# A change to a kernel

A Trainium2 kernel in raw Bass. Each change is traced through the code before it is run; then its result is given, and at the end why.

## The inputs

From the reference program:

~~~python
D_MODEL = 1024
BATCH = 1
SEQ = 512
DEPTH = 1
D_INNER = 2 * D_MODEL
SSD_HEAD_DIM = 64
SSD_HEADS = D_INNER // SSD_HEAD_DIM
SSD_GROUPS = 4
SSD_HEADS_PER_GROUP = SSD_HEADS // SSD_GROUPS
SSD_STATE = 128
CONV_WIDTH = 4
CHUNK = 128
XBC_WIDTH = D_INNER + 2 * SSD_GROUPS * SSD_STATE
DT_MIN = 0.001
DT_MAX = 0.1
POOL_WINDOWS = (2, 4, 8, 16)
POOL_GROUPS = len(POOL_WINDOWS)
POOL_WIDTH = D_MODEL
POOL_GROUP_WIDTH = POOL_WIDTH // POOL_GROUPS
N_BRANCHES = 2
D_FF = 4 * D_MODEL
N_MOD = 6
NORM_EPS = 1e-5
IN_SPLITS = (D_INNER,
             D_INNER + XBC_WIDTH,
             D_INNER + XBC_WIDTH + SSD_HEADS,
             D_INNER + XBC_WIDTH + SSD_HEADS + POOL_WIDTH)
IN_COLS = IN_SPLITS[-1] + N_BRANCHES * D_MODEL
ML_H = 4
ML_HD = D_MODEL // 8
ML_W = ML_H * ML_HD
ML_CONV = 4
ML_CHUNK = 64
ATT_H = 8
ATT_KV = 2
ATT_HD = 64
ATT_W = ATT_H * ATT_HD
WINDOW = 128
ATT_BLOCK = WINDOW
ROPE_THETA = 10000.0
MIX_W = ML_W + ATT_W
D_FF_2 = 2816
FFN_CONV = 3
def setup_inputs(seed=0):
    out = dict(first_inputs(seed))
    for name, value in second_inputs(seed + 1).items():
        if name != "x":
            out[name + "_2"] = value
    return out
def setup_inputs(seed=0):
    import zlib
    import numpy as np
    out = dict(_drawn_inputs(seed))
    spreads = {}
    factors = {'b_ada': 2.996,
     'conv_b': 8.0,
     'd_skip': 3.982,
     'ssd_norm_w': 3.702,
     'pre_mix_g_2': 4.133,
     'ml_conv_b_2': 64.0,
     'ml_i_b_2': 200.0,
     'ml_norm_g_2': 7.549,
     'attn_sinks_2': 4.611,
     'attn_norm_g_2': 4.135,
     'post_mix_g_2': 3.939,
     'pre_ffn_g_2': 2.952,
     'ffn_conv_b_2': 7.444,
     'post_ffn_g_2': 3.82}
    for name, (base, spread) in spreads.items():
        noise = np.random.default_rng([zlib.crc32(name.encode()), seed]).standard_normal(out[name].shape)
        drawn = base * np.exp(spread * noise) if base else spread * noise
        out[name] = __import__('jax').numpy.asarray(drawn.astype(out[name].dtype))
    for name, factor in factors.items():
        out[name] = (out[name] * factor).astype(out[name].dtype)
    return out
~~~

## The kernel

This version passes the check below. Parts that the changes do not touch are left out, as marked.

~~~python
from contextlib import ExitStack
import numpy as np
import concourse.bass as bass
from concourse import mybir
F32 = mybir.dt.float32
F32R = mybir.dt.float32r
ALU = mybir.AluOpType
ACT = mybir.ActivationFunctionType
AX_X = mybir.AxisListType.X
P = 128
D_MODEL = 1024
SEQ = 512
KD = D_MODEL // P
# ... lines 14 to 51 left out
class Unit:
    def __init__(self, name, weight, k0, kn, segs, act, ak0=0, token_major=False, first=True, last=True, tag=None,
# ... lines 54 to 56 left out
        self.cols = sum(w + pad for _, w, pad in segs)
# ... lines 58 to 62 left out
def plan_units():
# ... lines 64 to 103 left out
    for n, x in enumerate(u):
        if not x.first:
            job -= x.n_jobs
        x.n, x.job0 = n, job
# ... lines 108 to 116 left out
CONSTS = [("ident", P), ("tri", P), ("ones", P), ("band", 2 * P), ("cos", TC * 32), ("sin", TC * 32),
# ... lines 118 to 124 left out
PARAM_AT, N_PARAM = offsets(PARAMS)
CONST_AT, N_CONST = offsets(CONSTS)
def constants():
# ... lines 128 to 132 left out
    put("ident", p == f)
    put("tri", p <= f)
    put("ones", np.ones((P, P)))
# ... lines 136 to 164 left out
def by_rank(steps, rank):
    steps.sort(key=lambda s: rank.index(s[0]) if s[0] in rank else len(rank))
def plan_steps(units):
    before, mid, end = ({u.n: [] for u in units} for _ in range(3))
# ... lines 169 to 173 left out
    def slot(s):
        return (mid, end)[s % 2][s // 2]
    def square_sums(norm, units_of):
        for pair, n in enumerate(units_of[:-1]):
# ... lines 178 to 184 left out
    end[find("X1")] += [("seg_rows", 0)]
    mid[find("BC")] += [("seg_fill", 0)]
    for g in range(GROUPS):
        for t in range(4):
            slot(2 * find("X1", g) + t).append(("xs_turn", (g, t)))
        end[find("BC", g)] += [("silu", g)]
# ... lines 191 to 199 left out
    for n, t in enumerate(WINDOW_ORDER):
        slot(2 * at["U"][0] + 3 + n).append(("window", t))
    slot(2 * at["U"][0] + 3 + KD).append(("window_last", 0))
    for pair in range(3):
        (mid[at["OUT"][pair + 1]] if pair < 2 else end[at["OUT"][2]]).append(("sumsq", (1, pair)))
        (mid[at["DN"][10 + 2 * pair]] if pair < 2 else end[at["DN"][13]]).append(("sumsq", (2, pair)))
    mid[at["QA0"][0]] += [("rope_k", 0)]
    end[at["GA"][0]] += [("rope_q", 0), ("rope_q", 1), ("ml_gates", 0)]
    mid[at["QK"][0]] += [("ml_scan", 0)]
    end[at["QK"][0]] += [("rope_q", 2), ("rope_q", 3), ("ml_exp", 0)]
# ... lines 210 to 225 left out
    end[at["O1"][0]] += [("heads", 0)]
# ... lines 227 to 229 left out
    end[wo] += [all_sums(3)[-1]]
    mid[wo + 1] += [("sumsq", (4, 0))]
    end[wo + 1] += [("sum3", 0), ("norm", 3)]
    mid[wo + 2] += [("sumsq", (4, 1))]
    end[wo + 2] += [("sumsq", (4, 2))]
    for pair in range(3):
        (mid[at["FD"][10 + 2 * pair]] if pair < 2 else end[at["FD"][13]]).append(("sumsq", (6, pair)))
    last = []
    ada_due = (at["UP"][0], at["FU"][0])
    for p, n in enumerate(ada_slots(at)):
        mid[n].append(("ada_piece", p))
        if p + 2 < 80:
            end[n].append(("ada_load", p + 2))
        if p % 8 == 7:
            (end[n] if n + 1 in ada_due else mid[n + 1]).append(("ada_sum", p // 8 + 2))
    rank = ["silu", "b_turn", "ssd_out", "ssd_scores", "xs_turn", "ssd_turn", "rope_q", "ml_columns", "att_turn", "att_out",
            "att_scores", "k_turn", "att_join", "ml_out", "ml_scores"]
    for steps in (*mid.values(), *end.values()):
        by_rank(steps, rank)
    end[at["OUT"][3]].append(("cross", 1))
    end[at["DN"][15]].append(("cross", 2))
    end[at["WO"][3]].append(("cross", 5))
    end[at["FD"][15]].append(("cross", 6))
    order = [s for u in units for s in before[u.n] + mid[u.n] + end[u.n]] + last
    return before, mid, end, last, order
BANKS_OF = {"ada_sum": "B", "dt_turn": "A", "dt_sums": "A", "seg_rows": "A", "b_turn": "A", "ssd_scores": "ABC",
            "ssd_out": "DBC", "ssd_turn": "A", "rope_k": "A", "rope_q": "A", "ml_columns": "AD", "k_turn": "A",
            "att_scores": "BC", "att_turn": "BC", "att_out": "D", "ml_scores": "BC", "ml_out": "DBACAC",
            "att_join": "A", "cross": "CADB", "sum3": "D"}
SPREAD = (1, 2, 3, 4, 6)
def sum_stage(i):
    return i, KD // 2 - 1 if i in SPREAD else 0
def build(nc, stream, w_ada, w_ada2, x_in, params_in, consts_in, out):
    units = plan_units()
    before, mid, end, last, order = plan_steps(units)
    bank_use, used = {}, {b: 0 for b in "ABCD"}
    for stage in before[0][:4] + [("ada_sum", 1), ("ada_sum", 0)] + [s for s in order if s not in before[0][:4]]:
# ... lines 267 to 272 left out
        elif stage == ("cross", 5):
# ... lines 274 to 282 left out
    conv_at = {(u.n, t): 2 * i + t for i, u in enumerate(conv_units) for t in range(2)}
# ... lines 284 to 286 left out
    with ExitStack() as ctx:
        def alloc(stack, name, shape, dt=F32):
            return stack.enter_context(nc.sbuf_tensor(name, [P] + list(shape), dt))
# ... lines 290 to 304 left out
        tmp = alloc(ctx, "tmp", [4, SEQ])
        small = alloc(ctx, "small", [64])
        rstd = alloc(ctx, "rstd", [SEQ])
# ... lines 308 to 356 left out
        with ExitStack() as s7:
            s7.enter_context(nc.sbuf_tensor("skip7", [P, 2 * G2_HALF * SEQ + SEQ], F32))
            ysum = alloc(s7, "ysum", [KD, SEQ])
        main = [ctx.enter_context(nc.psum_tensor(f"main{i}", [P, SEQ], F32)) for i in range(4)]
        aux = {b: ctx.enter_context(nc.psum_tensor(f"aux{b}", [P, SEQ], F32)) for b in "ABCD"}
        def sem(name):
            return ctx.enter_context(nc.semaphore(name))
        main_full = [sem(f"main_full{i}") for i in range(4)]
        main_free = [sem(f"main_free{i}") for i in range(4)]
# ... lines 366 to 370 left out
        (par_in, x_in_sem, hi_done, lo_done, unit_done, dve_chain, act_chain, pool_chain, ada_used, conv_a,
         conv_d, conv_t, conv_s, turned, x_ready, ysum_ready, norm_sq, norm_use, norm_add, norm_rt, norm_tmp,
# ... lines 373 to 380 left out
         y_half, z_mul, x_pool, sq_z) = [
            sem(n) for n in (
                "par_in x_in_sem hi_done lo_done unit_done dve_chain act_chain pool_chain ada_used conv_a conv_d "
                "conv_t conv_s turned x_ready ysum_ready norm_sq norm_use norm_add norm_rt norm_tmp norm_hi norm_lo "
# ... lines 385 to 391 left out
                "y_half z_mul x_pool sq_z "
# ... lines 393 to 406 left out
        ident, tri, ones = cc("ident"), cc("tri"), cc("ones")
# ... lines 408 to 422 left out
                c = 2 * u.tag + t
                return mw_half[:, 4 * c:4 * c + 4], mb_half[:, c:c + 1]
            g = u.tag[0]
            c = 4 * g + 2 * u.tag[1] + t if u.name in ("X0", "X1") else 16 + 4 * t + g
            return cw_half[:, 4 * c:4 * c + 4], cb_half[:, c:c + 1]
        def mod_at(s):
            return mod[:, KD * s:KD * (s + 1)]
        acts = {"h": (h_hi, h_lo), "yT": (yt_hi, yt_lo), "pool": (p_hi, p_lo), "pv": (v_hi, v_lo),
                "mixed": (p_hi, p_lo), "hidden": (f_hi, f_lo), "hidden2": (g_hi, g_lo)}
        NORMS = [("x", 0, 0, "h"), ("x", 1, 3, "h"), ("x", 2, 6, "h"), ("x", None, None, "x"),
                 ("ysum", 3, None, "add"), ("x", 4, 9, "h"), ("ysum", 5, None, "add")]
        eps_both, weight_both, nothing = small[:, 20:21], small[:, 24:32], small[:, 36:52]
        NORM_EPS_OF = [pc("eps1"), pc("eps1"), eps_both, pc("eps1"), pc("eps2"), pc("eps2"), pc("eps2")]
        X_AT = [0, 8, 24, 24, None, 40, None]
        Y_AT = {4: 8, 6: 24}
        split_norms = [n for n, v in enumerate(NORMS) if v[3] == "h"]
# ... lines 439 to 444 stand in the diff
        def chunk(c):
            return slice(P * c, P * (c + 1))
        def sweep_slot(h, k):
            return aux["CDA"[k % 3]][:, 0:SEQ // 2] if h else tmp[:, 2 + k % 2, half_cols[(k // 2) % 2]]
        def low_made(i, h, k):
            if h:
                return norm_lo, KD * (ORDER[i] + 1) + k + 1
            if i == 5:
                return lo_half, KD + k + 1
            return (lo_pool if k % 2 else lo_half), KD // 2 * (i - 1) + k // 2 + 1
        def crossed(sem_a, sem_b, i, h, k):
            return (sem_a, KD * ORDER[i] + k + 1) if h == 0 else (sem_b, KD * (ORDER[i] + 1) + k + 1)
# ... lines 457 to 463 stand in the diff
                turn_of[6 * g + t] = ("xs_turn", (g, t))
        def win_slot(t):
            return 2 + (t // 2) % 2
        def units_over(k):
            u = units[k - 1]
            if u.last:
                j = u.job0 + u.n_jobs - 1
                return main_full[j % 4], j // 4 + 1
            return unit_done, sum(1 for v in units[:k] if not v.last)
        flat_k = k_tok[:, :, :, :].rearrange("p c h d -> p (c h d)")
        flat_v = v1[:, :, :, :].rearrange("p c h d -> p (c h d)")
        row_i, row_f, row_m, row_b = (flat_k[0:MH, SEQ * n:SEQ * (n + 1)] for n in range(4))
        row_e, row_t, row_z = (flat_v[0:MH, SEQ * n:SEQ * (n + 1)] for n in range(3))
        @block.sync
        def _(sp):
            def load_unit(u):
# ... lines 480 to 484 left out
            sp.dma_start(par[:, :], params_in).then_inc(par_in, 16)
            sp.dma_start(con[:, :], consts_in).then_inc(par_in, 16)
            sp.dma_start(x[:, :, :], x_in).then_inc(x_in_sem, 16)
            AHEAD = 4
            for s in (1, 0):
                load_unit(units[1 - s])
                for k in range(KD):
                    i = KD * (1 - s) + k - AHEAD
                    if i >= 0:
                        sp.wait_ge(first_in[i % KD], 16 * (i // KD + 1))
                    sp.dma_start(ada_first[:, KD * s + k, :],
                                 w_ada[P * k:P * (k + 1), ADA_COLS * s:ADA_COLS * (s + 1)]).then_inc(first_in[k], 16)
            for u in units:
                if u.name == "OUT" and u.tag == 2:
                    sp.wait_ge(mx_lo, KD)
                    sp.dma_start(x[:, :, :], x_in).then_inc(x_back, 16)
# ... lines 501 to 507 stand in the diff
        @block.gpsimd
        def _(pool):
            chain = [0]
            def link(ins):
                chain[0] += 1
                ins.then_inc(pool_chain, 1)
                pool.wait_ge(pool_chain, chain[0])
            def split_lo(u):
                s = u.n % 2
                k = u.kn * u.cols
                pool.wait_ge(hi_done, u.n + 1)
                if u.n >= 2:
                    pool.wait_ge(*units_over(u.n - 1))
                for a in range(0, k, LO_PIECE):
                    b = min(k, a + LO_PIECE)
                    ins = nc.gpsimd.tensor_tensor(w_lo[:, s, a:b], raw[:, s, a:b], w_hi[:, s, a:b], ALU.subtract)
# ... lines 524 to 568 left out
            def att_hi(i, n):
                for c in range(TC):
                    pool.wait_ge(ja_hi, c + 1)
                    nc.gpsimd.tensor_tensor(h_lo[:, 4:8, chunk(c)], att_t[c], h_hi[:, 4:8, chunk(c)],
# ... lines 573 to 578 left out
            def run(steps):
                for name, item in steps:
                    n = count.get(name, 0)
                    count[name] = n + 1
                    if name in stages:
                        stages[name](item, n)
            def odd_lows(i):
                cols = half_cols[0]
                for k in range(1, KD, 2):
                    pool.wait_ge(id_half, KD // 2 * (i - 1) + k // 2 + 1)
                    nc.gpsimd.tensor_tensor(h_lo[:, k, cols], sweep_slot(0, k), h_hi[:, k, cols],
                                            ALU.subtract).then_inc(lo_pool, 1)
            def add_residual(k, h):
                cols = half_cols[h]
                nc.gpsimd.tensor_tensor(x[:, k, cols], x[:, k, cols], ysum[:, k, cols], ALU.add).then_inc(x_pool, 1)
            def cross5():
                pool.wait_ge(x_ready, X_AT[3] + KD)
                for h in range(2):
                    for k in range(KD):
                        pool.wait_ge(z_mul, KD * h + k + 1)
# ... lines 599 to 606 stand in the diff
            for u in units:
                run(before[u.n])
                if u.n - 1 in crossing and u.name == "FU":
                    cross5()
                elif u.n - 1 in crossing:
                    odd_lows(crossing[u.n - 1])
                if u.n + 1 < len(units):
                    split_lo(units[u.n + 1])
                run(sorted(mid[u.n], key=xdt_first))
                run(sorted(end[u.n], key=xdt_first))
            cross6()
        @block.tensor
        def _(pe):
            def take(stage, k):
                b, use = bank_use[stage][k]
                if use:
                    pe.wait_ge(aux_free[b], use)
                return aux[b], aux_full[b]
# ... lines 625 to 635 left out
            def project(u, part, between=None):
# ... lines 637 to 647 left out
                for t in jobs:
                    j = u.job0 + t
                    bank = main[j % 4]
                    if u.first and j >= 4:
                        pe.wait_ge(main_free[j % 4], j // 4)
                    ks = range(u.kn)
                    if u.name == "WO":
                        ks = (4, 5, 6, 7, 0, 1, 2, 3)
                    if u.act == "pool":
                        ks = range(2 * (t // 2), 2 * (t // 2) + 2)
                        pe.wait_ge(pl_hi, KD)
                        pe.wait_ge(pl_lo, KD)
                    for k in ks:
# ... lines 661 to 672 left out
                        for a, w in ((ah, wh), (al, wh), (ah, wl)):
                            ka_ = k if u.act == "pool" else u.ak0 + k
                            start = u.first and k == ks[0] and a is ah and w is wh
                            stop = u.last and k == ks[-1] and w is wl
                            if u.halves:
                                ins = nc.tensor.matmul(bank[:, 0:SEQ // 2], w[:, k, chunk(t % 2)], a[:, ka_, half_cols[t // 2]],
                                                       start=start, stop=stop)
                            elif u.token_major:
                                ins = nc.tensor.matmul(bank[:, 0:u.cols], a[:, ka_, chunk(t)], w[:, k, :], start=start, stop=stop)
# ... lines 682 to 685 left out
                        at = t, list(ks).index(k)
# ... lines 687 to 691 left out
            def column_sums(i, h):
                bank, full = take(("cross", 5 if i == 4 else i), 2 * h)
                if h == 0:
                    pe.wait_ge(add_half, 2 * (i if i < 3 else i // 2 + 1))
                else:
                    pe.wait_ge(norm_add, (KD - 1) * (SPREAD.index(i) + 1))
                sums = acc4 if i == 4 else rstd
                for c in (2 * h, 2 * h + 1):
                    ins = nc.tensor.matmul(bank[:, c:c + 1], sums[:, chunk(c)], ones[:, 0:1], start=True, stop=True)
                ins.then_inc(full, 1)
            def spread(i, h):
                bank, full = take(("cross", 5 if i == 4 else i), 2 * h + 1 + (4 if i == 5 else 0))
                pe.wait_ge(root_half, 2 * (i - 1 if i < 3 else i - 2) + h + 1)
                for c in (2 * h, 2 * h + 1):
                    ins = nc.tensor.matmul(bank[:, chunk(c)], r_col[:, c:c + 1].to_broadcast([P, P]), ident, start=True, stop=True)
                ins.then_inc(full, 1)
            def behind_norm(u, i, h, at_k):
# ... lines 709 to 714 left out
                for t in tiles:
                    j = u.job0 + t
                    pe.wait_ge(main_free[j % 4], j // 4)
                for k in range(KD):
                    for a, w in ((h_hi, wh), (h_hi, wl), (h_lo, wh)):
# ... lines 720 to 724 left out
                        for t in tiles:
                            j = u.job0 + t
                            bank = main[j % 4]
                            if u.token_major:
                                ins = nc.tensor.matmul(bank[:, 0:u.cols], a[:, k, chunk(t)], w[:, k, :], start=start, stop=stop)
                            else:
                                ins = nc.tensor.matmul(bank[:, half_cols[h]], w[:, k, chunk(t)], a[:, k, half_cols[h]],
# ... lines 732 to 736 left out
            def square_columns(h, k):
                if k == 0:
                    take(("cross", 5), 4 + 2 * h)
                b = "CD"[h]
                pe.wait_ge(sq_z, KD * h + k + 1)
                for c in (2 * h, 2 * h + 1):
                    ins = nc.tensor.matmul(aux[b][:, c:c + 1], squares[:, k // 2, half_cols[k % 2]][:, P * (c % 2):P * (c % 2 + 1)],
                                           ones[:, 0:1], start=(k == 0 and c == 2 * h), stop=(k == KD - 1 and c == 2 * h + 1))
                if k == KD - 1:
                    ins.then_inc(aux_full[b], 1)
            def cross5(u, v):
                project(u, 0)
                run(mid[u.n])
                run(end[u.n])
                project(u, 1, ((2, 3), {(2, 6): lambda: column_sums(4, 0), (3, 2): lambda: spread(4, 0)}))
                for k in range(KD):
                    square_columns(0, k)
                    if k == 3:
                        column_sums(4, 1)
                    if k == 5:
                        spread(4, 1)
                spread(5, 0)
                behind_norm(v, 5, 0, {k: (lambda k=k: square_columns(1, k)) for k in range(KD)})
                spread(5, 1)
                behind_norm(v, 5, 1, {})
            def cross6(u):
                project(u, 0)
# ... lines 764 to 771 stand in the diff
                nc.tensor.matmul(bank[:, :], ones, rstd[:, :], start=True, stop=True).then_inc(full, 1)
            def cross(u, v, i):
                project(u, 0)
                run(mid[u.n])
                run(end[u.n])
                project(u, 1, ((2, 3), {(2, 6): lambda: column_sums(i, 0), (3, 2): lambda: spread(i, 0)}))
                behind_norm(v, i, 0, {2: lambda: column_sums(i, 1), 5: lambda: spread(i, 1)})
                behind_norm(v, i, 1, {})
            def sumsq(item, n):
                i, pair = item
                if i in SPREAD:
                    return
                if item == sum_stage(i):
                    bank, full = take(("sumsq", item), 0)
                for k in range(2 * pair, 2 * pair + 2):
                    pe.wait_ge(norm_sq, KD * i + k + 1)
                    ins = nc.tensor.matmul(aux["D"][:, :], ones, tmp[:, k % 2, :], start=(k == 0), stop=(k == KD - 1))
                    ins.then_inc(norm_use if k < KD - 1 else aux_full["D"], 1)
            def ada_sum(s, n):
                bank, full = take(("ada_sum", s), 0)
                pe.wait_ge(ada_ready, s + 1 if s > 1 else 2 - s)
                acc = ada_acc if s > 1 else ada_first[:, KD * s, :]
                for t in range(KD):
                    ins = nc.tensor.matmul(bank[:, t:t + 1], acc[:, chunk(t)], ones[:, 0:1], start=True, stop=True)
                ins.then_inc(full, 1)
            def dt_turn(i, n):
                bank, full = take(("dt_turn", 0), 0)
                pe.wait_ge(dt_f, 1)
                for c in range(TC):
                    ins = nc.tensor.transpose(bank[:, HEADS * c:HEADS * (c + 1)], sq_out[0:HEADS, chunk(c)], ident[0:HEADS, 0:HEADS])
                ins.then_inc(full, 1)
            def dt_sums(i, n):
                bank, full = take(("dt_sums", 0), 0)
# ... lines 805 to 807 left out
                for c in range(TC):
                    ins = nc.tensor.matmul(bank[:, P + HEADS * c:P + HEADS * (c + 1)], ones, dta[:, c, :], start=True, stop=True)
                ins.then_inc(full, 1)
            def seg_rows_(i, n):
                bank, full = take(("seg_rows", 0), 0)
                pe.wait_ge(seg_src, 1)
                for c in range(TC):
                    ins = nc.tensor.transpose(bank[:, chunk(c)], seg_left[:, c, :], ident)
                ins.then_inc(full, 1)
            def xs_turn(i, n):
                g, t = i
                bank, full = take(("xs_turn", i), 0)
                cn = conv_at[[u.n for u in conv_units if u.name == f"X{t // 2}"][g], t % 2]
                pe.wait_ge(conv_s, cn + 1)
                for c in range(TC):
                    ins = nc.tensor.transpose(bank[:, chunk(c)], tmp[:, cn % 2, chunk(c)], ident)
                ins.then_inc(full, 1)
            def b_turn(g, n):
                bank, full = take(("b_turn", g), 0)
                cn = conv_at[[u.n for u in conv_units if u.name == "BC"][g], 1]
                pe.wait_ge(conv_s, cn + 1)
                for c in range(TC):
                    ins = nc.tensor.transpose(bank[:, chunk(c)], bc[:, g % 2, 0, chunk(c)], ident)
                ins.then_inc(full, 1)
            def ssd_scores(i, n):
                g, c = i
                pe.wait_ge(dt_acs, 1)
                bank, full = take(("ssd_scores", i), 0)
                nc.tensor.matmul(bank[:, 0:P], bc[:, g % 2, 0, chunk(c)], bc[:, g % 2, 1, chunk(c)],
# ... lines 837 to 840 left out
                for b in range(2):
                    bank, full = take(("ssd_scores", i), 1 + b)
# ... lines 843 to 846 left out
            def ssd_out(i, n):
                g, c = i
                pe.wait_ge(b_ready, g + 1)
                bank, full = take(("ssd_out", i), 1)
                if c:
                    pe.wait_ge(st_ready, n)
                    nc.tensor.matmul(bank[:, :], bc[:, g % 2, 1, chunk(c)], state[:, :], start=True, stop=True).then_inc(full, 1)
                else:
                    nc.tensor.matmul(bank[:, 0:1], ident, ones[:, 0:1], start=True, stop=True).then_inc(full, 1)
                bank, full = take(("ssd_out", i), 2)
# ... lines 857 to 859 left out
                else:
                    nc.tensor.matmul(bank[:, 0:1], ident, ones[:, 0:1], start=True, stop=True).then_inc(full, 1)
                bank, full = take(("ssd_out", i), 0)
# ... lines 863 to 868 left out
            def ssd_turn(i, n):
                g, c = i
                bank, full = take(("ssd_turn", i), 0)
                pe.wait_ge(y_norm, n + 1)
                for t in range(4):
                    ins = nc.tensor.transpose(bank[:, chunk(t)], z[:, c, chunk(t)], ident)
                ins.then_inc(full, 1)
            def rope_k(i, n):
                bank, full = take(("rope_k", 0), 0)
                pe.wait_ge(rot_ready, TC)
                for c in range(TC):
                    ins = nc.tensor.transpose(bank[:, chunk(c)], k_rot[:, c, :], ident)
                ins.then_inc(full, 1)
            def rope_q(c, n):
                bank, full = take(("rope_q", c), 0)
                pe.wait_ge(rot_ready, TC + c + 1)
                for t in range(4):
                    ins = nc.tensor.transpose(bank[:, chunk(t)], hm[:, c, chunk(t)], ident)
# ... lines 887 to 889 left out
            def att_scores(q, n):
# ... lines 891 to 895 left out
                for b in range(2):
                    bank, full = take(("att_scores", q), b)
# ... lines 898 to 901 left out
            def att_turn(q, n):
                i = q // 2
                pe.wait_ge(sm_exp, q + 1)
                for b in range(2):
                    bank, full = take(("att_turn", q), b)
                    for j in range(2):
                        for r in range(2):
                            if i == 0 and r == 0:
                                continue
                            ins = nc.tensor.transpose(bank[:, 2 * P * j + P * r:2 * P * j + P * (r + 1)],
                                                      probs[q % 2][:, 2 * b + j, chunk(r)], ident)
                    ins.then_inc(full, 1)
            def att_out_(q, n):
                i, g = q // 2, q % 2
                bank, full = take(("att_out", q), 0)
# ... lines 917 to 925 left out
            def ml_columns(i, n):
                pe.wait_ge(mg_s, 1)
                bank, full = take(("ml_columns", 0), 0)
                for c in range(TC):
                    ins = nc.tensor.transpose(bank[:, chunk(c)], quant[:, chunk(c)], ident)
                ins.then_inc(full, 1)
                bank, full = take(("ml_columns", 0), 1)
                for hd in range(MH):
                    ins = nc.tensor.matmul(bank[:, TC * hd:TC * (hd + 1)], ident[0:MH, hd:hd + 1].to_broadcast([MH, P]),
                                           dec[0:MH, 0:TC], start=True, stop=True)
                ins.then_inc(full, 1)
            def k_turn(hd, n):
                bank, full = take(("k_turn", hd), 0)
                pe.wait_ge(conv_s, 24 + 4 + hd + 1)
                for c in range(TC):
                    ins = nc.tensor.transpose(bank[:, chunk(c)], qk[:, 4 + hd, chunk(c)], ident)
                ins.then_inc(full, 1)
            def ml_scores(c, n):
                bank, full = take(("ml_scores", c), 0)
                pe.wait_ge(conv_s, 24 + 8)
                for hd in range(MH):
                    ins = nc.tensor.matmul(bank[:, chunk(hd)], qk[:, 4 + hd, chunk(c)], qk[:, hd, chunk(c)], start=True, stop=True)
                ins.then_inc(full, 1)
                bank, full = take(("ml_scores", c), 1)
                for hd in range(MH):
                    ins = nc.tensor.matmul(bank[:, chunk(hd)], ident[0:MH, hd:hd + 1].to_broadcast([MH, P]),
                                           urow[0:MH, chunk(c)], start=True, stop=True)
                ins.then_inc(full, 1)
            def ml_out_(c, n):
                W = MD + 1
                for b in range(2):
                    bank, full = take(("ml_out", c), 2 + b)
                    pe.wait_ge(ml_cell, c + 1)
                    for j in range(2):
                        ins = nc.tensor.matmul(bank[:, W * j:W * (j + 1)], qk[:, 2 * b + j, chunk(c)], cell[:, 2 * b + j, :], start=True, stop=True)
# ... lines 961 to 966 left out
                for b in range(2):
                    bank, full = take(("ml_out", c), b)
# ... lines 969 to 971 left out
                for b in range(2):
                    bank, full = take(("ml_out", c), 4 + b)
# ... lines 974 to 977 left out
            def att_join(c, n):
                bank, full = take(("att_join", c), 0)
                pe.wait_ge(at_out, c + 1)
                for t in range(4):
                    ins = nc.tensor.transpose(bank[:, chunk(t)], qa[:, c, t, :], ident)
                ins.then_inc(full, 1)
            def join(c, n):
                bank, full = take(("join", c), 0)
                pe.wait_ge(ml_out, c + 1)
                for t in range(MH):
                    ins = nc.tensor.transpose(bank[:, chunk(t)], hm[:, c, chunk(t)], ident)
# ... lines 989 to 995 left out
            def run(steps):
                for name, item in steps:
                    n = count.get(name, 0)
                    count[name] = n + 1
                    if name in stages:
                        stages[name](item, n)
# ... lines 1002 to 1005 left out
            for u in units:
                if u.n:
                    run(before[u.n])
                if u.n in crossing:
# ... lines 1010 to 1013 left out
                    else:
                        cross(u, units[u.n + 1], crossing[u.n])
                    continue
                if u.n - 1 in crossing:
                    run(mid[u.n])
                    run(end[u.n])
# ... lines 1020 to 1025 left out
                run(end[u.n])
            run(last)
        @block.scalar
        def _(act):
# ... lines 1030 to 1042 left out
            def tile(j):
                act.wait_ge(main_full[j % 4], j // 4 + 1)
                return main[j % 4], main_free[j % 4]
# ... lines 1046 to 1052 left out
            def convolve(u, t):
# ... lines 1054 to 1059 left out
                bank, free = tile(u.job0 + t)
# ... lines 1061 to 1070 left out
            def evict(u, t):
                j = u.job0 + t
# ... lines 1073 to 1170 left out
            def sumsq(item, n):
# ... lines 1172 to 1175 left out
                if item == (4, 0):
                    act.wait_ge(norm_add, (KD - 1) * (SPREAD.index(3) + 1))
                for k in range(2 * pair, 2 * pair + 2):
                    if i == 0:
                        act.wait_ge(x_in_sem, 16)
                    elif src == "x":
                        act.wait_ge(x_ready, X_AT[i] - KD + k + 1)
                    else:
                        act.wait_ge(ysum_ready, Y_AT[i] - KD + k + 1)
                    if i in SPREAD:
                        if k >= 3:
                            act.wait_ge(norm_add, (KD - 1) * SPREAD.index(i) + k - 2)
# ... lines 1188 to 1191 left out
                    if i in SPREAD and k == 0:
                        to = acc4 if i == 4 else rstd[:, :]
                    run_act(to, a[:, k, :], ACT.Square,
                            scale=weight_both[:, k:k + 1] if i == 2 else 1.0).then_inc(norm_sq, 1)
            def norm(i, n):
# ... lines 1197 to 1201 left out
                run_act(rstd[:, :], bank[:, :], ACT.Sqrt, bias=NORM_EPS_OF[i], scale=1.0 / D_MODEL).then_inc(norm_rt, 1)
                if kind == "h":
                    m = split_norms.index(i)
# ... lines 1205 to 1210 left out
            def root_half_of(i, h, b):
                bank, free = full(("cross", 5 if i in (4, 5) else i), b)
# ... lines 1213 to 1219 left out
            def cross5(u, v):
                def square4(k, h):
                    cols = half_cols[h]
                    bank, free = tile(u.job0 + 2 * h + k - (KD - 2))
                    act.wait_ge(norm_add, (KD - 1) * SPREAD.index(4) + k - 2)
                    run_act(tmp[:, k % 2, cols], bank[:, 0:SEQ // 2], ACT.Square).then_inc(norm_sq if h else sq_half, 1)
# ... lines 1226 to 1228 left out
                def square_z(k, h):
                    act.wait_ge(x_pool, KD * h + k + 1)
                    run_act(squares[:, k // 2, half_cols[k % 2]], x[:, k, half_cols[h]], ACT.Square).then_inc(sq_z, 1)
                run(mid[u.n])
                run(end[u.n])
                run_act(small[:, 21:22], ones[:, 0:1], ACT.Sqrt)
# ... lines 1235 to 1249 left out
                j = u.job0 + 1
# ... lines 1251 to 1259 left out
            def cross6(u):
                def square6(k, h):
# ... lines 1262 to 1264 left out
                    else:
                        act.wait_ge(y_half, 2 + k - (KD - 2) + 1)
                        act.wait_ge(norm_add, (KD - 1) * SPREAD.index(6) + k - 2)
                    run_act(tmp[:, k % 2, cols], ysum[:, k, cols], ACT.Square).then_inc(norm_sq if h else sq_half, 1)
                run(mid[u.n])
                run(end[u.n])
                run_act(small[:, 21:22], ones[:, 0:1], ACT.Sqrt)
# ... lines 1272 to 1275 left out
            def cross(u, v, i):
                def square(k, h):
                    if h == 0:
                        act.wait_ge(x_half, 2 * (i - 1) + k - KD + 3)
                        act.wait_ge(norm_add, (KD - 1) * SPREAD.index(i) + k - 2)
                    else:
                        act.wait_ge(x_ready, X_AT[i] - KD + k + 1)
                    cols = half_cols[h]
                    run_act(tmp[:, k % 2, cols], x[:, k, cols], ACT.Square,
                            scale=weight_both[:, k:k + 1] if i == 2 else 1.0).then_inc(norm_sq if h else sq_half, 1)
                def root_of(h):
                    bank, free = full(("cross", i), 2 * h)
# ... lines 1288 to 1297 left out
                run(end[u.n])
                run_act(small[:, 21:22], ones[:, 0:1], ACT.Sqrt)
# ... lines 1300 to 1302 left out
                j = u.job0 + 1
# ... lines 1304 to 1314 left out
            def dt_gates(i, n):
# ... lines 1316 to 1319 left out
                run_act(edec[:, :, :], edec[:, :, :], ACT.Ln, bias=ones[:, 0:1]).then_inc(dt_e, 1)
# ... lines 1321 to 1326 left out
            def seg_rows_(i, n):
                bank, _ = full(("seg_rows", 0), 0)
# ... lines 1329 to 1331 left out
                link(run_act(seg_left[0:2 * HEADS, :, :], each64(ones[0:2 * HEADS, :], TC), ACT.Copy))
# ... lines 1333 to 1374 left out
            def ssd_turn(i, n):
# ... lines 1376 to 1379 left out
                run_act(yt_hi[:, :, chunk(c)], y_turned[:, :, :], ACT.Copy).then_inc(yt_h, 1)
# ... lines 1381 to 1393 left out
            def att_exp(q, n):
                ks = slice(P, 2 * P) if q < 2 else slice(0, 2 * P)
                act.wait_ge(sm_max, q + 1)
                pr, st = probs[q % 2], att[:, q % 4, :]
                for j in range(4):
                    run_act(pr[:, j, ks], pr[:, j, ks], ACT.Exp, bias=st[:, 8 + j:9 + j], accum_out=st[:, 12 + j:13 + j])
# ... lines 1400 to 1415 left out
            def ml_gates(i, n):
# ... lines 1417 to 1419 left out
                run_act(row_e, row_e, ACT.Ln, bias=ones[0:MH, 0:1]).then_inc(mg_e, 1)
# ... lines 1421 to 1436 left out
            def att_hi(i, n):
                act.wait_ge(*units_over(unit_at["WO"][0]))
                for c in range(TC):
                    act.wait_ge(ja_t, c + 1)
                    run_act(h_hi[:, 4:8, chunk(c)], att_t[c], ACT.Copy).then_inc(ja_hi, 1)
            def join(c, n):
                act.wait_ge(jn_t, c + 1)
                run_act(h_hi[:, 0:4, chunk(c)], tmp[:, c, :].rearrange("p (t d) -> p t d", t=4), ACT.Copy).then_inc(jn_hi, 1)
# ... lines 1445 to 1449 left out
            def act_order(step):
                rank = ["ssd_scores", "ssd_norm", "ssd_out", "rope_q", "att_turn", "k_turn", "att_exp"]
                return rank.index(step[0]) if step[0] in rank else len(rank)
            def run(steps):
                for name, item in steps:
                    n = count.get(name, 0)
                    count[name] = n + 1
                    if name in stages:
                        stages[name](item, n)
# ... lines 1459 to 1461 left out
            run_act(ident_r[:, :], ident, ACT.Copy)
# ... lines 1463 to 1468 left out
            for u in units:
# ... lines 1470 to 1472 left out
                if u.n in crossing:
# ... lines 1474 to 1477 left out
                    else:
                        cross(u, units[u.n + 1], crossing[u.n])
# ... lines 1480 to 1488 left out
                run(sorted(end[u.n], key=act_order))
# ... lines 1490 to 1492 left out
        def _(dve):
# ... lines 1494 to 1503 left out
            def tile(j):
                dve.wait_ge(main_full[j % 4], j // 4 + 1)
                return main[j % 4], main_free[j % 4]
            open_silu = []
            def convolve(u, t):
                cn = conv_at[u.n, t]
                w, _ = conv_par(u, t)
                bank, free = tile(u.job0 + t)
# ... lines 1512 to 1545 left out
            def evict(u, t):
                j = u.job0 + t
# ... lines 1548 to 1579 left out
                elif u.name == "BP":
# ... lines 1581 to 1583 left out
                    jg = units[unit_at["GP"][0]].job0 + k
                    dve.wait_ge(main_free[jg % 4], jg // 4 + 1)
# ... lines 1586 to 1591 left out
                elif u.name == "OUT":
# ... lines 1593 to 1597 left out
                    dve.sem_inc(x_ready, 1)
# ... lines 1599 to 1606 left out
                elif u.name == "DN":
# ... lines 1608 to 1611 left out
                    dve.sem_inc(x_ready, 1)
# ... lines 1613 to 1697 left out
            def sumsq(item, n):
                i, pair = item
                if i in SPREAD:
                    to = acc4 if i == 4 else rstd[:, :]
                    for k in range(max(1, 2 * pair), 2 * pair + 2):
                        dve.wait_ge(norm_sq, squared(i) + k + 1)
                        link(tt(to, to, tmp[:, k % 2, :], ALU.add))
                        dve.sem_inc(norm_add, 1)
            def reciprocal_root(i):
                dve.wait_ge(norm_rt, 2 if i else 1)
                link(nc.vector.reciprocal(rstd[:, :], rstd[:, :]))
                dve.sem_inc(aux_free["D"], 1)
            def norm(i, n):
                src, m_, _, kind = NORMS[i]
# ... lines 1712 to 1715 left out
                if kind == "x":
                    for k in range(KD):
                        stt(x[:, k, :], x[:, k, :], scale[:, k:k + 1], rstd[:, :], ALU.mult, ALU.mult).then_inc(x_ready, 1)
                elif kind == "add":
                    for k in range(KD):
                        link(stt(ysum[:, k, :], ysum[:, k, :], scale[:, k:k + 1], rstd[:, :], ALU.mult, ALU.mult))
                        tt(x[:, k, :], x[:, k, :], ysum[:, k, :], ALU.add).then_inc(x_ready, 1)
                else:
                    m = split_norms.index(i)
# ... lines 1725 to 1727 left out
                    for k in range(KD + 1):
                        if k < KD:
                            if k >= 2:
                                dve.wait_ge(norm_lo, KD * m + k - 1)
                            stt(tmp[:, 2 + k % 2, :], x[:, k, :], scale[:, k:k + 1], rstd[:, :], ALU.mult,
# ... lines 1733 to 1738 left out
            def add_square_of(i, k, h):
                cols = half_cols[h]
                if h:
                    dve.wait_ge(norm_sq, squared(i) + k + 1)
                else:
                    dve.wait_ge(sq_half, 2 * (i // 2) + k - KD + 3)
                to = (acc4 if i == 4 else rstd[:, :])[:, cols]
                link(tt(to, to, tmp[:, k % 2, cols], ALU.add))
                dve.sem_inc(norm_add if h else add_half, 1)
            def invert_of(i, h):
                c = slice(2 * h, 2 * h + 2)
                dve.wait_ge(rt_half, 2 * (i - 2) + h + 1)
                nc.vector.reciprocal(r_col[:, c], root[:, c]).then_inc(root_half, 1)
# ... lines 1752 to 1754 left out
            def cross5(u, v):
                scale, shift = mul[:, NORMS[5][1], :], mod_at(NORMS[5][2])
                spread = [None, None]
                def product(k, h):
                    cols = half_cols[h]
                    if k == 0:
                        spread[h] = full(("cross", 5), 2 * h + 5)
# ... lines 1762 to 1771 left out
                def z_products(h, ks):
                    r, free = full(("cross", 5), 2 * h + 1)
                    for k in ks:
# ... lines 1775 to 1777 left out
                        if k == KD - 1:
                            link(ins)
                            dve.sem_inc(free, 1)
                            dve.sem_inc(z_mul, 1)
                        else:
                            ins.then_inc(z_mul, 1)
                run(mid[u.n])
                add_square_of(4, KD - 2, 0)
                add_square_of(4, KD - 1, 0)
                run(end[u.n])
                invert_of(4, 0)
                dve.wait_ge(ysum_ready, Y_AT[4] - 2)
                z_products(0, range(KD))
                add_square_of(4, KD - 2, 1)
                add_square_of(4, KD - 1, 1)
                invert_of(4, 1)
                z_products(1, range(3))
                invert_of(5, 0)
                z_products(1, range(3, KD))
                dve.wait_ge(x_pool, KD)
# ... lines 1798 to 1801 left out
                        low(k - 2, 0)
                invert_of(5, 1)
                dve.wait_ge(lo_half, 2 * KD)
                dve.wait_ge(*units_over(v.n))
                for k in range(KD + 2):
                    if k < KD:
                        product(k, 1)
                    if k >= 2:
                        low(k - 2, 1)
                dve.wait_ge(norm_lo, KD * 4)
                for b in "CADB":
                    dve.sem_inc(aux_free[b], 1)
            def cross6(u):
                def evict_half(k, h):
                    bank, free = tile(u.job0 + 2 * h + k - (KD - 2))
                    cols = half_cols[h]
# ... lines 1818 to 1843 stand in the diff
                scale, shift = mul[:, NORMS[i][1], :], mod_at(NORMS[i][2])
                spread = [None, None]
                def evict_half(k, h):
                    j = u.job0 + 2 * h + k - (KD - 2)
                    bank, free = tile(j)
                    cols = half_cols[h]
                    link(stt(x[:, k, cols], bank[:, 0:SEQ // 2], gate[:, k:k + 1], x[:, k, cols], ALU.mult, ALU.add))
                    dve.sem_inc(free, 1)
                    dve.sem_inc(x_ready if h else x_half, 1)
                def add_square(k, h):
                    if h == 0:
                        dve.wait_ge(sq_half, 2 * (i - 1) + k - KD + 3)
                    else:
                        dve.wait_ge(norm_sq, squared(i) + k + 1)
                    cols = half_cols[h]
                    link(tt(rstd[:, cols], rstd[:, cols], tmp[:, k % 2, cols], ALU.add))
                    dve.sem_inc(norm_add if h else add_half, 1)
# ... lines 1861 to 1864 left out
                def product(k, h):
                    cols = half_cols[h]
                    if k == 0:
                        spread[h] = full(("cross", i), 2 * h + 1)
# ... lines 1869 to 1889 left out
                evict_half(KD - 2, 0)
                add_square(KD - 2, 0)
                evict_half(KD - 1, 0)
                add_square(KD - 1, 0)
                run(end[u.n])
                invert(0)
                evict_half(KD - 2, 1)
                for k in range(KD + 1):
# ... lines 1898 to 1903 left out
                    if k == 2:
                        add_square(KD - 2, 1)
                        evict_half(KD - 1, 1)
# ... lines 1907 to 1987 left out
            def ssd_turn(i, n):
# ... lines 1989 to 1998 left out
                link(tt(yt_lo[:, :, chunk(c)], y_turned[:, :, :], yt_hi[:, :, chunk(c)], ALU.subtract))
                dve.sem_inc(yt_l, 1)
            def window(t, n):
                w = POOL_WINDOWS[t // 2]
                j = units[unit_at["U"][n // 2]].job0 + n % 2
                dve.wait_ge(main_free[j % 4], j // 4 + 1)
# ... lines 2005 to 2026 left out
            def att_scores(q, n):
                g = q % 2
                ks = slice(P, 2 * P) if q < 2 else slice(0, 2 * P)
# ... lines 2030 to 2032 left out
                for b in range(2):
                    bank, free = full(("att_scores", q), b)
                    ins = stt(pr[:, 2 * b:2 * b + 2, ks], bank[:, :].rearrange("p (j k) -> p j k", j=2)[:, :, ks],
                              float(AD) ** -0.5, each(cc("band", ks.start, ks.stop), 2), ALU.mult, ALU.add)
                    link(ins)
                    dve.sem_inc(free, 1)
                link(nc.vector.tensor_reduce(st[:, 0:4], pr[:, :, ks], AX_X, ALU.max))
# ... lines 2040 to 2064 left out
            def ml_scan(i, n):
# ... lines 2066 to 2068 left out
                for c in range(TC):
                    scan(row_b[:, chunk(c)], row_f[:, chunk(c)], row_z[:, chunk(c)], 0.0, ALU.add, ALU.add)
# ... lines 2071 to 2073 left out
                for c in range(TC):
                    m_prev = 0.0 if c == 0 else row_m[:, P * c - 1:P * c]
                    ts(row_t[:, chunk(c)], urow[0:MH, chunk(c)], m_prev, None, ALU.add)
                    ins = ts(row_z[:, chunk(c)], quant[0:MH, chunk(c)], urow[0:MH, P * (c + 1) - 1:P * (c + 1)], None, ALU.add)
# ... lines 2078 to 2090 left out
            def ml_scores(c, n):
                bank_s, free_s = full(("ml_scores", c), 0)
                bank_u, free_u = full(("ml_scores", c), 1)
                for hd in range(MH):
                    ins = ts(tmp[:, 0, chunk(hd)], bank_u[:, chunk(hd)], qcol[:, c, hd:hd + 1], 0.0, ALU.add, ALU.min)
# ... lines 2096 to 2160 left out
            def join_lo(c):
# ... lines 2162 to 2164 left out
                tt(h_lo[:, 0:4, chunk(c)], tmp[:, c, :].rearrange("p (t d) -> p t d", t=4), h_hi[:, 0:4, chunk(c)],
# ... lines 2166 to 2188 left out
            def run(steps):
                for name, item in steps:
                    n = count.get(name, 0)
                    count[name] = n + 1
                    if name in stages:
                        stages[name](item, n)
# ... lines 2195 to 2208 left out
            for n, s in enumerate((1, 0)):
# ... lines 2210 to 2215 left out
            for n, s in enumerate((1, 0)):
                ada_sum(s, n)
            for u in units:
                run(before[u.n])
                if u.n in crossing:
# ... lines 2221 to 2224 left out
                    else:
                        cross(u, units[u.n + 1], crossing[u.n])
# ... lines 2227 to 2234 left out
                run(end[u.n])
# ... lines 2236 to 2251 left out
def pack_params(inputs):
# ... lines 2253 to 2268 left out
    at, _ = PARAM_AT["gate_b"]
# ... lines 2270 to 2293 left out
~~~

## The check

Each version is built for the chip and then run in the instruction-level simulator with its race detector on. The run must end, and the outputs must be finite and agree with the reference within bounds. A version can fail by a data race, a semaphore race, a deadlock, NaN or inf, wrong values, a read of memory that it has not written, or a refusal by the build. The simulator fills memory that was never written with NaN and refuses most reads of bytes that still belong to an earlier tile.

## Change 1, to the kernel above

~~~diff
--- before.py
+++ after.py
@@ -439,6 +439,9 @@
         crossing = {unit_at["OUT"][3]: 1, unit_at["DN"][15]: 2, unit_at["WO"][3]: 5, unit_at["FD"][15]: 6}
         ORDER = {1: 0, 2: 1, 5: 2}
         acc4, squares = qk[:, 0, :], qk[:, 1:5, :]
+        OUT_ORDER = (1, 3, 0, 5, 7, 2, 6, 4)
+        BY_DVE = (0, 2, 4)
+        BY_POOL = tuple(k for k in OUT_ORDER if k not in BY_DVE)
         half_cols = (slice(0, SEQ // 2), slice(SEQ // 2, SEQ))
         root, r_col = small[:, 52:56], small[:, 56:60]
         first_unit_after = {0: 0, 1: unit_at["UP"][0], 2: unit_at["KV"][0], 5: unit_at["FU"][0]}
@@ -457,7 +460,9 @@
         def squared(i):
             return KD * (i if i < 5 else i - 1)
         def added(k, h):
-            return (x_pool, 2 * KD + KD // 2 * h + k // 2 + 1) if k % 2 else (x_ready, 4 * KD + KD // 2 * h + k // 2 + 1)
+            if k in BY_POOL:
+                return x_pool, 2 * KD + len(BY_POOL) * h + BY_POOL.index(k) + 1
+            return x_ready, 4 * KD + len(BY_DVE) * h + BY_DVE.index(k) + 1
         turn_of = {}
         for g in range(GROUPS):
             for t in range(4):
@@ -501,7 +506,7 @@
                 if u.n >= 2:
                     load_unit(u)
             for h in range(2):
-                for k in range(KD):
+                for k in OUT_ORDER:
                     sp.wait_ge(*added(k, h))
                     sp.dma_start(out[:, k, half_cols[h]], x[:, k, half_cols[h]]).then_inc(out_done, 16)
             sp.wait_ge(out_done, 32 * KD)
@@ -599,8 +604,8 @@
                         add_residual(k, h)
             def cross6():
                 for h in range(2):
-                    for k in range(1, KD, 2):
-                        pool.wait_ge(z_mul, 2 * KD + KD // 2 * h + k // 2 + 1)
+                    for n, k in enumerate(BY_POOL):
+                        pool.wait_ge(z_mul, 2 * KD + len(BY_POOL) * h + n + 1)
                         add_residual(k, h)
             link(nc.gpsimd.memset(small[:, 60:64], -0.5))
             split_lo(units[0])
@@ -764,8 +769,20 @@
                 run(mid[u.n])
                 run(end[u.n])
                 project(u, 1, ((2, 3), {(2, 4): lambda: column_sums(6, 0), (3, 1): lambda: spread(6, 0)}))
-                column_sums(6, 1)
+                last_columns(u)
                 spread(6, 1)
+            def last_columns(u):
+                pe.wait_ge(main_free[u.job0 % 4], u.job0 // 4 + 1)
+                for _ in range(4):
+                    nc.tensor.matmul(main[u.job0 % 4][:, 0:P], ident, ident, start=True, stop=True)
+                bank, full = take(("cross", 6), 2)
+                pe.wait_ge(norm_add, (KD - 1) * (SPREAD.index(6) + 1) - 1)
+                for c in (2, 3):
+                    nc.tensor.matmul(bank[:, c:c + 1], rstd[:, chunk(c)], ones[:, 0:1], start=(c == 2), stop=False)
+                pe.wait_ge(norm_sq, squared(6) + KD)
+                for c in (2, 3):
+                    ins = nc.tensor.matmul(bank[:, c:c + 1], tmp[:, (KD - 1) % 2, chunk(c)], ones[:, 0:1], start=False, stop=(c == 3))
+                ins.then_inc(full, 1)
             def sum3(i, n):
                 bank, full = take(("sum3", 0), 0)
                 pe.wait_ge(norm_add, (KD - 1) * (SPREAD.index(3) + 1))
@@ -1818,26 +1835,33 @@
                     link(tt(ysum[:, k, cols], ysum[:, k, cols], bank[:, 0:SEQ // 2], ALU.add))
                     dve.sem_inc(free, 1)
                     dve.sem_inc(ysum_ready if h else y_half, 1)
-                def output(h):
+                def output(h, ks):
                     cols = half_cols[h]
                     r, free = full(("cross", 6), 2 * h + 1)
-                    for k in (1, 0, 3, 2, 5, 4, 7, 6):
+                    for k in ks:
                         ins = scale_y(5, k, h, r)
-                        if k % 2:
+                        if k in BY_POOL:
                             ins.then_inc(z_mul, 1)
                         else:
                             link(ins)
                             tt(x[:, k, cols], x[:, k, cols], ysum[:, k, cols], ALU.add).then_inc(x_ready, 1)
                 run(mid[u.n])
                 dve.wait_ge(ysum_ready, 16)
-                for h in range(2):
-                    for k in (KD - 2, KD - 1):
-                        evict_half(k, h)
-                        add_square_of(6, k, h)
-                    if h == 0:
-                        run(end[u.n])
-                    invert_of(6, h)
-                    output(h)
+                for k in (KD - 2, KD - 1):
+                    evict_half(k, 0)
+                    add_square_of(6, k, 0)
+                run(end[u.n])
+                invert_of(6, 0)
+                evict_half(KD - 2, 1)
+                output(0, OUT_ORDER[:2])
+                add_square_of(6, KD - 2, 1)
+                evict_half(KD - 1, 1)
+                output(0, OUT_ORDER[2:5])
+                invert_of(6, 1)
+                output(0, OUT_ORDER[5:6])
+                output(1, OUT_ORDER[:2])
+                output(0, OUT_ORDER[6:])
+                output(1, OUT_ORDER[2:])
             def cross(u, v, i):
                 m = split_norms.index(i)
                 gate = mul[:, 6, :] if u.name == "OUT" else mod_at(5)
~~~

### Trace

1. The diff in order.
 - Hunk 1: new tuples `OUT_ORDER = (1, 3, 0, 5, 7, 2, 6, 4)`, `BY_DVE = (0, 2, 4)`, and `BY_POOL`, which evaluates to (1, 3, 5, 7, 6).
 - Hunk 2: `added(k, h)` returns new thresholds on `x_pool` and `x_ready`.
 - Hunk 3: the SP output DMAs of `x[:, k, half]` follow `OUT_ORDER`.
 - Hunk 4: pool `cross6` walks `BY_POOL` with new `z_mul` thresholds.
 - Hunk 5: PE `last_columns` replaces `column_sums(6, 1)`. It touches main bank `u.job0 % 4`, aux bank D, `rstd`, `tmp`, `norm_add` and `norm_sq`.
 - Hunk 6: DVE `output(h, ks)` takes a list. Halves 0 and 1 are interleaved, and `add_square_of(6, KD - 1, 1)` disappears.

2. Main bank in `last_columns`. Could the four identity matmuls overwrite a bank DVE still reads? The wait is `main_free[u.job0 % 4] >= u.job0 // 4 + 1`. Project asks for `j // 4` before job j, so the extra one is the release of job `job0`. DVE's `evict_half(6, 0)` takes `tile(u.job0 + 0)`, links the read and then does `dve.sem_inc(free, 1)`. `project(u, 1)` uses jobs `job0 + 2` and `job0 + 3`, which are other banks. Nobody reads the dummy result. `ident` is an SBUF constant in use as a matmul operand elsewhere, and a 128-column fp32 output fits a bank. This closes on the linked `sem_inc(free, 1)`.

3. Bank D accumulation. `take(("cross", 6), 2)` on "CADB" gives D, the same use as before. Order of matmuls: column 2 with start, column 3 without, then columns 2 and 3 without. The Trainium skill's PSUM page says the first flagged matmul clears bits over the whole bank and that an unflagged one overwrites where the bit is clear and adds where it is set. Column 3's first write therefore overwrites, and both second writes add. The increment sits on the last matmul. The sum is right.

4. `norm_add` threshold. The wait is 7 * (4 + 1) - 1 = 34. The four earlier SPREAD norms give 28. For norm 6, `sumsq` pairs 0 to 2 add k = 1..5, giving 33. `add_square_of(6, 6, 1)` gives 34. The first-half adds go to `add_half`. The removed k = 7 second-half add would have been the 35th, and last_columns no longer asks for it. ACT's printed wait for norm 6 is 28 + k - 2, at most 33. At 34, `rstd[:, chunk(2)]` and `rstd[:, chunk(3)]` hold k = 0..6.

5. The k = 7 squares. `squared(6)` = 40, and PE waits `norm_sq >= 48`, which is `square6(7, 1)`'s completion into `tmp[:, 1, 256:512]`. PE reads `tmp[:, 1, chunk(2)]` and `chunk(3)`, the same bytes. No printed later writer touches them. Every square is counted once, so this closes.

6. Does the DVE order deadlock? `invert_of(6, 0)` needs root 0, which needs `column_sums(6, 0)` at PE place (2, 4). The adds it waits for have already been issued on DVE. `evict_half(6, 1)` needs job 2, which finishes before PE's `spread(6, 0)` at (3, 1). `output(0, (1, 3))` needs that spread, whose `root_half` wait `invert_of(6, 0)` meets. `add_square_of(6, 6, 1)` needs the square of the half evicted just before. `evict_half(7, 1)` needs job 3. `invert_of(6, 1)` needs `last_columns`, whose inputs are 34 adds and ACT's 48th square, both reachable. `output(1, ...)` needs `spread(6, 1)`, issued after `last_columns`. No cycle appears in the printed lines; ACT's lines 1272-1275 are left out.

7. DVE's own additions and SP. DVE does k = 0 h0 in `output(0, (0, 5, 7))`, k = 2 h0 in `OUT_ORDER[5:6]`, k = 4 h0 in `OUT_ORDER[6:]` = (6, 4), then 0, 2, 4 of h1. `x_ready` beyond 4 * KD = 32 reaches 33, 34, 35, 36, 37, 38. `added` gives 32 + 3h + index + 1, the same values. Each product is linked before its add. These outputs are ordered.

8. Pool's order and `z_mul`. Is the n-th increment really the product the n-th Pool wait expects? The base is 16, from cross5's 2 * KD increments. Listing the DVE calls and only the members of `BY_POOL`:
 - `output(0, OUT_ORDER[:2])`: (1, h0) = 17, (3, h0) = 18.
 - `output(0, OUT_ORDER[2:5])`: (5, h0) = 19, (7, h0) = 20.
 - `output(0, OUT_ORDER[5:6])`: k = 2 only, by DVE, no increment.
 - `output(1, OUT_ORDER[:2])`: (1, h1) = 21, (3, h1) = 22.
 - `output(0, OUT_ORDER[6:])`: (6, h0) = 23.
 - `output(1, OUT_ORDER[2:])`: (5, h1) = 24, (7, h1) = 25, (6, h1) = 26.
 Pool waits `2 * KD + len(BY_POOL) * h + n + 1`. For h = 0 that is 17, 18, 19, 20 for k = 1, 3, 5, 7 and 21 for k = 6. For h = 1 it is 22, 23, 24, 25, 26 for k = 1, 3, 5, 7, 6.

9. Comparison. (1, h0) to (7, h0) match. (6, h0) waits for 21, but its product raises 23; 21 belongs to (1, h1). Pool can then run `tensor_tensor(x[:, 6, 0:256], x[:, 6, 0:256], ysum[:, 6, 0:256], ALU.add)` while DVE still has the products (3, h1) and (6, h0) ahead of it. `scale_y(5, 6, 0, r)` has its body left out, but `output` follows it by adding `ysum[:, k, cols]`, so it writes that slice. The h1 waits 22 to 26 are each at or after their own product (21, 22, 24, 25, 26), except that k = 5 waits 24 and k = 3 waits 23, which are late or exact. Only (6, h0) is early.

10. Does something else order that pair? Pool's `cross6` has no other wait. `add_residual` only increments `x_pool`. DVE waits on nothing from Pool between the two `output` calls. Nor does a late Pool save it: DVE stalls for `spread(6, 1)` before (1, h1), which lets Pool drain its first four adds and stand at 21. The Pool read and the DVE write of `ysum[:, 6, 0:256]` are unordered.

11. Hunk 3 on SP. `added(6, 0)` is `x_pool` 16 + 5 = 21, the fifth Pool add, and so counts Pool's own order correctly. SP would faithfully send out whatever that early add produced, possibly with unscaled `ysum`.

12. Weighing. The warm-up matmuls, the split column sums, the reduced `norm_add` count and the `x_ready` numbering all hold. The fault is the interleaving of halves in DVE's `output` calls against Pool's half-by-half numbering of `z_mul`. All increments come from DVE in queue order, so the semaphore itself is unambiguous. What fails is the access it should guard: Pool's read of `ysum[:, 6, first half]` against DVE's write. Wrong values would be the consequence, but with the race detector on, a data race is the forecast first failure.

Verdict before the run: it fails with a data race (chance of passing: 3 in 100).

### Result

The version failed with a data race.

~~~text
RaceCondition: Single-core race (core 0)
READ(ysum) without proper synchronization with prior op WRITE(ysum) which is DVE instruction #1211, but this READ is only synchronized with DVE instructions through #1209.
Prior Instruction I-17230 : DVE TensorScalarPtr wait:S[aux_fullA]>=68 out=[dt.float32@ysum_set+3072:[[4096, 128], [1, 256]]] in=[dt.float32@ysum_set+3072:[[4096, 128], [1, 256]], dt.float32@mul_set+46:[[64, 128], [1, 1]], dt.float32@auxA_set:[[512, 128], [1, 256]]] op0=AluOpType.mult reverse0=False op1=AluOpType.mult reverse1=False apply_transpose=False is_tensor_scalar_addr=False is_scalar_tensor_tensor=True is_tensor_tensor_scan=False negate_second_output=False  update:S[z_mul]++1
Current Instruction I-1498 :  PL TensorTensor wait:S[z_mul]>=21 out=[dt.float32@x_set+3072:[[4096, 128], [1, 256]]] in=[dt.float32@x_set+3072:[[4096, 128], [1, 256]], dt.float32@ysum_set+3072:[[4096, 128], [1, 256]]] op=AluOpType.add  update:S[x_pool]++1
~~~

## Trying a fix

Step 9 found it: offset 3072 is k = 6, first half. Pool's read waits `z_mul` >= 21, reached at DVE #1209; the write is #1211, which raises 23. The repair has to issue (6, h0) before `output(1, OUT_ORDER[:2])`, so Pool's numbering holds and the halves stay interleaved.

~~~diff
--- before.py
+++ after.py
@@ -1859,7 +1859,7 @@
                 output(0, OUT_ORDER[2:5])
                 invert_of(6, 1)
-                output(0, OUT_ORDER[5:6])
+                output(0, OUT_ORDER[5:7])
                 output(1, OUT_ORDER[:2])
-                output(0, OUT_ORDER[6:])
+                output(0, OUT_ORDER[7:])
                 output(1, OUT_ORDER[2:])
             def cross(u, v, i):
~~~

DVE now raises `z_mul` to 21 with (6, h0), then 22 and 23 with (1, h1) and (3, h1), then 24 to 26, so every Pool wait meets its own product. `x_ready` keeps its order: 0, 2, 4 of each half. The moved product needs only the first spread, already awaited, so no new cycle arises. The remaining risk is a fault hidden behind this one, in `last_columns` or in left-out ACT lines; it looks small. Chance of passing: 90 in 100.

The patched version passed the check.

The run confirms the forecast in the simulator; the patched version was not run on a chip. The patch cures the fault by matching DVE's issue order to Pool's counts. It gives up one part of the interleaving: (6, h0) no longer follows (1, h1) and (3, h1), while k = 4 still does. Reordering DVE was not the only repair, though the try says that the repair "has to" do so: Pool's `cross6` could instead wait for 23 at (6, h0) (not run). No run tested the other hunks alone.

## Why change 1 failed

A `z_mul` count names no item: it shows how many of the products that raise it DVE has completed, in queue order. Each threshold in Pool's `cross6` therefore guards its read if it is the position of its own product, or a later one, in that order. Before the change DVE finished half 0 before half 1, which kept the half-by-half numbering matched.

A chip would be harmed too: the Trainium skill's architecture page says engines run in parallel and synchronize only through semaphores, so Pool could add an unscaled or partly written `ysum` (not run).

The trace in hindsight. The forecast was right, and steps 8 and 9 decided it by setting each increment beside each wait. Step 10's claim that DVE stalls for `spread(6, 1)` is a timing argument; the fault does not need it. Step 6 rested in part on ACT lines left out. The patched version's pass bears out, for the simulator, the split column sums, the 34 on `norm_add`, the dummy matmuls and the absence of a deadlock, since it keeps all of them.

To carry over. When a producer's loop over halves is split and interleaved while the consumer computes its thresholds from position, list every increment in issue order beside every awaited count, and check that each count names the consumer's own item or a later one.
